# A change to a kernel

A Trainium2 kernel in raw Bass. Each change is traced through the code before it is run; then its result is given, and at the end why.

## The inputs

From the reference program:

~~~python
D_MODEL = 1024
BATCH = 1
SEQ = 256
DEPTH = 2
EPS = 1e-6
GLA_HEADS = 4
GLA_DK = 128
GLA_DV = 256
GLA_GATE_RANK = 16
GLA_GATE_TAU = 16.0
GLA_CHUNK = 64
GLA_PROJ = GLA_HEADS * (2 * GLA_DK + 2 * GLA_DV) + GLA_GATE_RANK
SWA_HEADS = 16
SWA_KV_HEADS = 4
SWA_GROUP = SWA_HEADS // SWA_KV_HEADS
SWA_HEAD_DIM = 64
SWA_WINDOW = 128
SWA_BLOCK = 128
ROT_DIM = SWA_HEAD_DIM // 4
ROPE_THETA = 500000.0
PEER_HEADS = 8
PEER_N_KEYS = 128
PEER_EXPERTS = PEER_N_KEYS * PEER_N_KEYS
PEER_TOPK = 16
PEER_QDIM = 256
PEER_BLOCK = 128
CHUNK = 64
Q_BLOCK = 128
D_FF = 4 * D_MODEL
A_HEADS = 4
A_DQK = 128
A_DV = D_MODEL // A_HEADS
B_HEADS = 8
B_NOPE = 128
B_ROPE = 64
B_VDIM = D_MODEL // B_HEADS
B_QLORA = 384
B_KVLORA = 256
ROPE_THETA_2 = 10000.0
N_A = DEPTH // 2
N_B = DEPTH - N_A
A_PROJ = A_HEADS * (2 * A_DQK + A_DV) + D_MODEL + 2 * A_HEADS
_drawn_inputs = setup_inputs
def setup_inputs(seed=0):
    out = dict(first_inputs(seed))
    for name, value in second_inputs(seed + 1).items():
        if name != "x":
            out[name + "_2"] = value
    return out
def setup_inputs(seed=0):
    import zlib
    import numpy as np
    out = dict(_drawn_inputs(seed))
    spreads = {}
    factors = {'norm_g': 3.314,
     'gla_b_g2': 4.359,
     'gla_norm_g': 7.062,
     'kv_mod_b': 6.407,
     'kv_norm_g': 8.0,
     'swa_sinks': 8.0,
     'mod_b_2': 2.682,
     'norm_g_2': 3.094,
     'a_head_norm_2': 8.0,
     'b_q_norm_2': 8.0,
     'kv_mod_b_2': 8.0,
     'kv_norm_2': 8.0,
     'kv_lora_norm_2': 8.0}
    for name, (base, spread) in spreads.items():
        noise = np.random.default_rng([zlib.crc32(name.encode()), seed]).standard_normal(out[name].shape)
        drawn = base * np.exp(spread * noise) if base else spread * noise
        out[name] = __import__('jax').numpy.asarray(drawn.astype(out[name].dtype))
    for name, factor in factors.items():
        out[name] = (out[name] * factor).astype(out[name].dtype)
    return out
~~~

## The kernel

This version passes the check below. Parts that the changes do not touch are left out, as marked.

~~~python
from contextlib import ExitStack
import numpy as np
import concourse.bass as bass
from concourse import mybir
from concourse.alu_op_type import AluOpType as ALU
ACT = mybir.ActivationFunctionType
AX = mybir.AxisListType.X
F32 = mybir.dt.float32
# ... lines 9 to 15 stand in the diff
SEQ = 256
NT = SEQ // P
EPS = 1e-6
SLAB = 2048
RING = 2
BANK = 512
NEG = -1.0e30
# ... lines 23 to 26 left out
PEER_H, KEYS, TOPK = 8, 128, 16
N_EXP = KEYS * KEYS
# ... lines 29 to 49 left out
for _name, _n in PLAN:
    for _ in range(_n):
# ... lines 52 to 91 left out
TWO_PI_B = float(np.float32(round((TWO_PI - TWO_PI_A) * 2**21) / 2**21))
TWO_PI_C = float(np.float32(TWO_PI - TWO_PI_A - TWO_PI_B))
def build(nc, io, marks):
    new_marks = {}
    with ExitStack() as ctx:
        def sb(name, shape, dt=F32):
            return ctx.enter_context(nc.sbuf_tensor(name, shape, dt))
        def sem(name):
            return ctx.enter_context(nc.semaphore(name))
# ... lines 101 to 116 left out
        gate = sb("gate", [P, KEYS * SEQ])
        ring = sb("ring", [P, RING, SLAB])
        small = sb("small", [P, 4224])
        cols = sb("cols", [P, N_COLS])
        rows = sb("rows", [P, N_ROWS_KEPT])
        subk = sb("subk", [P, 2, 2, KEYS])
# ... lines 123 to 130 left out
        iota = sb("iota", [P, P])
        band = sb("band", [P, 2 * P])
        after = sb("after", [P, 2 * P])
# ... lines 134 to 137 left out
        ps = ctx.enter_context(nc.psum_tensor("ps", [P, 8, BANK], F32))
        pos_i = sb("pos_i", [P, 4], I32)
        q_i = sb("q_i", [P, NT * 40], I32)
# ... lines 141 to 153 left out
        class Area:
            def __init__(self, buf, at=0):
                self.buf, self.at = buf, at
            def take(self, *shape):
                n = int(np.prod(shape))
                ap = self.buf[:, self.at:self.at + n]
                self.at += n
                if len(shape) == 2:
                    return ap.rearrange("p (a b) -> p a b", a=shape[0])
                if len(shape) == 3:
                    return ap.rearrange("p (a b c) -> p a b c", a=shape[0], b=shape[1])
                if len(shape) == 4:
                    return ap.rearrange("p (a b c d) -> p a b c d", a=shape[0], b=shape[1], c=shape[2])
                return ap
        def bc(ap, *shape):
            return ap.to_broadcast([P, *shape])
# ... lines 170 to 178 left out
        vector_steps, scalar_steps, tensor_steps, gpsimd_steps = (
            sem("vector_steps"), sem("scalar_steps"), sem("tensor_steps"), sem("gpsimd_steps"))
        slab_landed = [[sem(f"slab_landed{j}_{e}") for e in range(2)] for j in range(RING)]
        slab_used = sem("slab_used")
        hi_made, lo_made = sem("hi_made"), sem("lo_made")
        gate_lo_made = sem("gate_lo_made")
        hi_free, lo_free = sem("hi_free"), sem("lo_free")
        banks_free = sem("routes_banks_free")
        x_kept, x_back = sem("x_kept"), sem("x_back")
        sems = {"V": vector_steps, "A": scalar_steps, "T": tensor_steps, "G": gpsimd_steps, "S": slab_used, "L": lo_free}
        cols_landed, inputs_landed = sem("cols_landed"), sem("inputs_landed")
        c_landed, x_landed, c_kept = sem("c_landed"), sem("x_landed"), sem("c_kept")
        c_row_landed, c_loop_landed = sem("c_row_landed"), sem("c_loop_landed")
        gla_in_landed = sem("gla_inputs_landed")
        head_norm_landed = sem("head_norm_landed")
        scale_landed, shift_landed, first_mod_landed = (
            [sem(f"{q}_landed{k}") for k in range(DC)] for q in ("first_scale", "first_shift", "first_mod"))
        first_mod_used = sem("first_mod_used")
        mod_landed = [sem("mod_landed0"), sem("mod_landed1")]
        mod_used = sem("mod_used")
        strip_stored = sem("strip_stored")
        u_drained, u_copied, u_added = sem("u_drained"), sem("u_copied"), sem("u_added")
        hot_rows, hot_cols = sem("hot_rows"), sem("hot_cols")
        hot_equal = sem("hot_equal")
        mlp_drained, mlp_squared, hid_made = sem("mlp_drained"), sem("mlp_squared"), sem("hid_made")
        routes_full = sem("routes_full")
        out_written = sem("out_written")
# ... lines 206 to 208 left out
            def step(self, mark=None):
                self.n += 1
                if mark:
                    new_marks[mark] = (self.key, self.n)
                return 1
            def wait_ge(self, semaphore, value):
                if self.seen.get(id(semaphore), 0) < value:
                    self.seen[id(semaphore)] = value
                    self.eng.wait_ge(semaphore, value)
# ... lines 218 to 235 left out
        c_row = gate[:, KEYS * SEQ - D:KEYS * SEQ]
        dkv_w = gate[:, DKV_AT:DKV_AT + DKV]
        qb_rope_w = gate[:, QB_ROPE_AT:QB_ROPE_AT + QB_ROPE]
        dkv_landed, qb_rope_landed = sem("dkv_landed"), sem("qb_rope_landed")
        assert DKV_AT + DKV <= KEYS * SEQ - D and QB_ROPE_AT + QB_ROPE <= DKV_AT
        assert MLP_ROOM + 2 * DC * SEQ + 2 * (FF // P) * SEQ <= DKV_AT
        c2_row = gate[0:1, GLA_AT + DC * D + 2 * D:GLA_AT + DC * D + 3 * D]
        def c_row_load(eng, l):
            eng.dma_start(c_row, io["c_kept"][l].partition_broadcast(P)).then_inc(c_row_landed, 16)
        def c_loop_load(eng, l):
            eng.dma_start(c_loop, io["c_kept"][l].partition_broadcast(P)).then_inc(c_loop_landed, 16)
        def first_loads_sync(sp):
            sp.dma_start(c_row, io["c_rows"][0].partition_broadcast(P)).then_inc(c_landed, 16)
            sp.dma_start(c2_row, io["c_rows"][1:2]).then_inc(c_landed, 16)
            sp.dma_start(cols[:, :], io["cols"]).then_inc(cols_landed, 16)
            sp.dma_start(x[:, :, :], io["x"]).then_inc(x_landed, 16)
            for c in range(DC):
                if c == DC // 2:
                    sp.dma_start(gla_wgl, io["w_gl"]).then_inc(gla_in_landed, 16)
                    sp.dma_start(gla_wg2[0:16], io["w_g2"]).then_inc(gla_in_landed, 16)
                sp.dma_start(shift_mod[:, c, :], io["mod"][PLACE[MOD1[0] + SH1] * DC + c]).then_inc(shift_landed[c], 16)
        GLA_INPUTS = 2 * 16
        def scale_loads(eng, first, last):
            for c in range(first, last):
                eng.dma_start(first_mod[:, c, :], io["mod"][PLACE[MOD1[0] + SC1] * DC + c]).then_inc(scale_landed[c], 16)
        def inputs_gpsimd(pool):
            pool.dma_start(rows[:, :], io["rows"][0, 0:N_ROWS_KEPT].partition_broadcast(P)).then_inc(inputs_landed, 16)
            pool.dma_start(pos_i[:, :], io["pos"]).then_inc(inputs_landed, 16)
            pool.dma_start(subk[:, :, :, :], io["subk"]).then_inc(inputs_landed, 16)
            pool.dma_start(w_gates[:, :, :], io["w_gates"]).then_inc(inputs_landed, 16)
            pool.dma_start(gla_ng, io["rows"][0, ROWS["gla_norm"]:ROWS["gla_norm"] + DV].partition_broadcast(P)).then_inc(inputs_landed, 16)
# ... lines 267 to 270 left out
        def chunk_product(w, start, out, c_act=c_row):
            return nc.vector.tensor_tensor_reduce(out=w, in0=w, in1=c_act, scale=1.0, scalar=start,
                                                  op0=ALU.mult, op1=ALU.add, accum_out=out)
# ... lines 274 to 276 left out
        def first_mod_loads(pool, first, last):
            for s in range(first, last):
                for k in range(DC):
                    pool.wait_ge(first_mod_used, FIRST_CHUNKS + ((s - 3) * DC + k + 1 if s > 2 else 0))
                    pool.dma_start(first_mod[:, k, :], io["mod"][s * DC + k]).then_inc(first_mod_landed[k], 16)
# ... lines 282 to 296 left out
        def strip_loads_gpsimd(pool, l):
            def load(i, k):
                pool.dma_start(mod_slots[k % 2], io["mod"][bass.ds(i * DC + (V_FIRST[l] * DC + k), 1), :, :]
# ... lines 300 to 317 left out
        def strip_store_vector(v, l, n):
            v.eng.wait_ge(mod_used, n * DC + (l * LOOP_STRIPS * DC + DC))
            s = n + V_FIRST[l]
            nc.vector.tensor_tensor(
                modc[:, bass.ds(s, 1), :].rearrange("p a n -> p (a n)"), strip_part[:, :],
                cols[:, bass.ds(s * 8 + COLS["mod_b"], 8)], ALU.add).then_inc(strip_stored, 1)
        side_landed = [sem(f"side_landed{n}") for n in range(4)]
        side_slots = [small[:, n * D:(n + 1) * D] for n in range(4)]
        def side_loads_gpsimd(g, stage, first=0, last=None):
            for s in SIDE_STRIPS[stage][first:last]:
                for k in range(DC):
# ... lines 329 to 331 left out
                    g.eng.dma_start(side_slots[n % 4], io["mod"][PLACE[s] * DC + k]).then_inc(side_landed[n % 4], 16)
# ... lines 333 to 361 left out
        def row_store(v, name, bank, dst=row):
# ... lines 363 to 374 left out
        def stats_scalar(a, name, after, src=None, n=D, parts=NT):
# ... lines 376 to 400 left out
        def heads_var_vector(v, name, i):
            v.wait_ge(*when(f"{name}{i}.ss"))
            nc.vector.tensor_scalar(stat[:, 16 + 4 * i:20 + 4 * i], stat[:, 4 * i:4 * i + 4], 1.0 / DV, EPS,
                                    ALU.mult, ALU.add).then_inc(vector_steps, v.step(f"{name}{i}.var"))
# ... lines 405 to 425 left out
        def c_kept_gpsimd(g):
            g.wait_ge(*when("c2_act"))
            g.eng.dma_start(io["c_kept"][0:1], c_row[0:1]).then_inc(c_kept, 16)
            g.eng.dma_start(io["c_kept"][1:2], c2_row).then_inc(c_kept, 16)
# ... lines 430 to 492 left out
        def turned_vector(v, name, dst, mul=None, add=None, bank=0, chunks=DC, out=None):
# ... lines 494 to 530 left out
        def gemm_M(t, name, weights, chunks, per, width, src, ready, bank=0, last_by_tile=False):
# ... lines 532 to 665 left out
        def turned_hi_scalar(a, name, dst, bank=0):
# ... lines 667 to 670 left out
        def turned_lo_vector(v, name, dst, hi, bank=0):
# ... lines 672 to 699 left out
        def stat_col(s, kind, i, nb=0):
# ... lines 701 to 710 left out
        def tile_squares_scalar(a, name, s, x_name, between=None):
# ... lines 712 to 724 left out
        def tile_norm_scalar(a, name, x_name, between=None):
# ... lines 726 to 729 left out
        def tile_var_vector(v, name, s, i, whole):
            v.wait_ge(*when(f"{name}.ss{i}0"))
            nc.vector.tensor_scalar(stat_col(s, "var" if whole else "part", i), stat_col(s, "ss", i), 1.0 / D, EPS,
                                    ALU.mult, ALU.add).then_inc(vector_steps, v.step(f"{name}.var{i}"))
# ... lines 734 to 804 left out
        def scale_vector(v, name, dst, gain, sc):
            nc.vector.scalar_tensor_tensor(out=dst[:, :], in0=modc[:, PLACE[sc], :], scalar=1.0, in1=gain,
                                           op0=ALU.add, op1=ALU.mult).then_inc(vector_steps, v.step(f"{name}.scale"))
# ... lines 808 to 839 left out
        def constants_gpsimd(g):
# ... lines 841 to 846 left out
            nc.gpsimd.affine_select(out=ident[:, :], in_=ident[:, :], compare_op=ALU.not_equal, fill=1.0, base=0,
                                    pattern=[[-1, P]], channel_multiplier=1).then_inc(gpsimd_steps, g.step())
            for m in (band, after):
                nc.gpsimd.affine_select(out=m[:, P:], in_=m[:, P:], compare_op=ALU.is_ge, fill=NEG, base=0,
                                        pattern=[[-1, P]], channel_multiplier=1).then_inc(gpsimd_steps, g.step())
            nc.gpsimd.affine_select(out=band[:, 0:P], in_=band[:, 0:P], compare_op=ALU.is_ge, fill=NEG, base=-1,
                                    pattern=[[1, P]], channel_multiplier=-1).then_inc(gpsimd_steps, g.step())
            nc.gpsimd.affine_select(out=upper[:, :], in_=upper[:, :], compare_op=ALU.is_ge, fill=0.0, base=0,
                                    pattern=[[1, P]], channel_multiplier=-1).then_inc(gpsimd_steps, g.step())
            nc.gpsimd.memset(blockm[0:CHUNK, P + CHUNK:], NEG).then_inc(gpsimd_steps, g.step())
            nc.gpsimd.affine_select(out=gmask_f[:, :], in_=gmask_f[:, :], compare_op=ALU.is_ge, fill=0.0, base=0,
                                    pattern=[[1, P]], channel_multiplier=-1).then_inc(gpsimd_steps, g.step())
            g.wait_ge(gpsimd_steps, g.n)
            nc.gpsimd.memset(gmask_f[0:CHUNK, CHUNK:P], 0.0).then_inc(gpsimd_steps, g.step("constants"))
        def trig_vector(v):
# ... lines 862 to 883 left out
            def fold(dst):
                for cmp, lim, add in ((ALU.is_gt, TWO_PI / 2, -TWO_PI), (ALU.is_lt, -TWO_PI / 2, TWO_PI)):
                    nc.vector.tensor_scalar(qf, dst, lim, add, cmp, ALU.mult).then_inc(vector_steps, v.step())
                    v.wait_ge(vector_steps, v.n)
                    nc.vector.tensor_tensor(dst, dst, qf, ALU.add).then_inc(vector_steps, v.step())
                    v.wait_ge(vector_steps, v.n)
                nc.vector.tensor_scalar(dst, dst, 3.1415925, -3.1415925, ALU.min, ALU.max) \
# ... lines 891 to 896 left out
            nc.vector.tensor_scalar(tc, af, TWO_PI / 4, None, ALU.add).then_inc(vector_steps, v.step())
# ... lines 898 to 919 left out
        assert S1.at <= KEYS * SEQ
        v_, og = (small[:, n * NT * D:(n + 1) * NT * D].rearrange("p (a b) -> p a b", a=NT) for n in range(2))
# ... lines 922 to 1006 left out
        def gla_scalar(a):
# ... lines 1008 to 1010 left out
            def out(g):
                a.wait_ge(*when(f"gla_qk.full{g}"))
                dst = (q if g < 2 else k)[:, 2 * (g % 2):2 * (g % 2) + 2, :].rearrange("p a b -> p (a b)")
                nc.scalar.activation(dst, ps[:, g, :], ACT.Copy).then_inc(scalar_steps, a.step(f"gla_qk.out{g}"))
# ... lines 1015 to 1068 left out
        def gla_vector(v):
# ... lines 1070 to 1078 left out
            for h in range(H_GLA):
                v.wait_ge(*when(f"z.full{h // 2}"))
                nc.vector.tensor_scalar(b_[:, h, :], ps[:, 5 + h // 2, (h % 2) * SEQ:(h % 2 + 1) * SEQ],
                                        cols[:, COLS["b_g2"] + h:COLS["b_g2"] + h + 1], None, ALU.add) \
# ... lines 1083 to 1103 left out
            nc.vector.tensor_tensor_scan(b_flat, restart, en, 0.0, ALU.mult, ALU.add) \
# ... lines 1105 to 1122 left out
            nc.vector.scalar_tensor_tensor(out=qf, in0=qf, scalar=float(P) ** -0.5, in1=ep,
# ... lines 1124 to 1141 left out
            for i in range(NT):
# ... lines 1143 to 1146 left out
                nc.vector.copy_predicated(st, gmask_f.bitcast(U32).unsqueeze(1).to_broadcast([P, H_GLA, P]),
# ... lines 1148 to 1153 left out
            for n in range(NCH - 1):
                bk = 4 + 2 * (n % 2)
                v.wait_ge(*when(f"gla.kv{n}"))
                for h in range(H_GLA):
# ... lines 1158 to 1160 left out
                    else:
                        at = (n + 1) * CHUNK - 1
                        ins = nc.vector.scalar_tensor_tensor(out=state[:, n, h, :], in0=state[:, n - 1, h, :],
                                                             scalar=e_pos[:, h, at:at + 1], in1=src,
                                                             op0=ALU.mult, op1=ALU.add)
# ... lines 1166 to 1168 left out
            nc.vector.tensor_tensor(og.rearrange("p a (h e) -> p (a h) e", e=DV),
                                    og.rearrange("p a (h e) -> p (a h) e", e=DV),
                                    gla_ng.unsqueeze(1).to_broadcast([P, NT * H_GLA, DV]), ALU.mult) \
# ... lines 1172 to 1191 left out
        A = Area(small)
# ... lines 1193 to 1195 left out
        top_i = A.take(2 * PEER_H * TOPK).bitcast(U32).rearrange("p (a b) -> p a b", b=TOPK)
        cand = A.take(TOPK * TOPK)
        cand2 = A.take(TOPK * TOPK)
        c_i = A.take(HK).bitcast(U32)
        c_part = A.take(HK).bitcast(U32)
        c_pf = A.take(HK)
        match = A.take(4, TOPK, TOPK)
        s_left = cand2[:, 0:KEYS]
        assert A.at <= 4224
# ... lines 1205 to 1220 stand in the diff
            for b in range(blocks):
                tile = TILE0[weights] + b
                bk = (b // 2) % nbanks
                out = ps[:, bk, (b % 2) * SEQ:(b % 2 + 1) * SEQ]
                if b % 2 == 0:
                    for mark in free[bk]:
                        t.wait_ge(*when(mark))
# ... lines 1228 to 1251 left out
        def peer_score_tensor(t, l):
            split_gemm_T(t, f"pq{l}", f"peer_q{l}", 2 * PEER_H, hT_hi, hT_lo)
            for i in range(NT):
                for g in range(2 * PEER_H):
# ... lines 1256 to 1260 left out
                    ins = nc.tensor.matmul(ps[:, bk, (g % 4) * KEYS:(g % 4 + 1) * KEYS], peer_qT[:, g, i * P:(i + 1) * P],
# ... lines 1262 to 1320 left out
        def split_hi_scalar(a, name, i, j, e, per=4):
# ... lines 1322 to 1351 left out
        def peer_score_scalar(a, l):
# ... lines 1353 to 1402 left out
            def step(i, first=False):
                for j in range(8):
                    for e in range(2):
                        if j or not first:
                            split_hi_scalar(a, f"u{l}", i, j, e, 8)
                    if j:
                        drain(i, j - 1)
                    elif not first:
                        drain(i - 1, 7)
                    if j == 4 and isinstance(i, int) and i == 3:
                        a.wait_ge(*when(f"chosen{l}"))
                        w = e_sel[:, 2, :, :].rearrange("p a b -> p (a b)")
                        nc.scalar.activation(w, w, ACT.Exp).then_inc(scalar_steps, a.step(f"weights{l}.exp"))
# ... lines 1416 to 1431 left out
            a.eng.wait_ge(banks_free, (2 * l + 1) * GROUPS + 2)
# ... lines 1433 to 1449 left out
        def peer_choose_vector(v, l):
# ... lines 1451 to 1469 left out
            for i in range(NT):
# ... lines 1471 to 1476 left out
                for h in range(PEER_H):
                    v.wait_ge(vector_steps, v.n)
                    nc.vector.tensor_tensor(
                        cand.rearrange("p (a b) -> p a b", a=TOPK),
                        top_v[:, 2 * h, :].unsqueeze(2).to_broadcast([P, TOPK, TOPK]),
                        top_v[:, 2 * h + 1, :].unsqueeze(1).to_broadcast([P, TOPK, TOPK]), ALU.add) \
# ... lines 1483 to 1486 left out
                for part, (op, n) in enumerate(((ALU.logical_shift_right, 4), (ALU.bitwise_and, 15))):
# ... lines 1488 to 1491 left out
                    for hh in range(2):
                        cut = slice(hh * 64, hh * 64 + 64)
                        ranks = match.rearrange("p a b c -> p (a b) c")
                        nc.vector.tensor_tensor(
                            ranks, c_pf[:, cut].unsqueeze(2).to_broadcast([P, 4 * TOPK, TOPK]),
                            iota[:, 0:TOPK].unsqueeze(1).to_broadcast([P, 4 * TOPK, TOPK]), ALU.is_equal) \
# ... lines 1498 to 1500 left out
                        nc.vector.tensor_tensor(
                            match, match, ids.unsqueeze(2).to_broadcast([P, 4, TOPK, TOPK]), ALU.mult) \
                            .then_inc(vector_steps, v.step())
                        v.wait_ge(vector_steps, v.n)
                        nc.vector.tensor_reduce(e_sel[:, part, i, cut], match.rearrange("p a b c -> p (a b) c"),
                                                AX, ALU.add).then_inc(vector_steps, v.step())
# ... lines 1507 to 1509 left out
            nc.vector.tensor_copy(big.unsqueeze(2), w[:, :, 0:1]).then_inc(vector_steps, v.step())
            v.wait_ge(vector_steps, v.n)
            nc.vector.tensor_tensor(w, w, big.unsqueeze(2).to_broadcast([P, NT * PEER_H, TOPK]), ALU.subtract) \
                .then_inc(vector_steps, v.step(f"chosen{l}"))
            v.wait_ge(*when(f"weights{l}.exp"))
            nc.vector.tensor_reduce(big, w, AX, ALU.add).then_inc(vector_steps, v.step())
# ... lines 1516 to 1518 left out
            nc.vector.tensor_tensor(w, w, stat[:, 16:32].unsqueeze(2).to_broadcast([P, NT * PEER_H, TOPK]), ALU.mult) \
                .then_inc(vector_steps, v.step(f"weights{l}"))
            for i in range(NT):
                v.wait_ge(*when(f"sel{l}.turned{i}"))
                if i == 0:
                    v.wait_ge(*when(f"sel{l}.turned1"))
                for n in range(2):
# ... lines 1526 to 1534 stand in the diff
                    .then_inc(vector_steps, v.step())
                v.wait_ge(vector_steps, v.n)
                if n < W_PARTS - 1:
                    nc.vector.tensor_tensor(w_left, w_left, selT[:, 2 + n, :, 0], ALU.subtract) \
                        .then_inc(vector_steps, v.step())
                    v.wait_ge(vector_steps, v.n)
        def peer_turn_tensor(t, l):
# ... lines 1542 to 1549 left out
        def at(ap2d, i, step, off, n):
            if isinstance(i, int):
                return ap2d[:, i * step + off:i * step + off + n]
            return ap2d[:, bass.ds(i * step + off, n)]
        def routes_group_vector(v, p, i, j, first):
            r = j % 2
            if not (first and j < 2 and p == 0):
                v.eng.wait_ge(routes_full, i * 8 + (p * GROUPS + j - 1))
# ... lines 1558 to 1564 stand in the diff
                    ap = selT[:, m, 64 * i + 8 * j:64 * i + 8 * j + 8, :]
                else:
                    ap = selT[:, m, bass.ds(i * 64 + 8 * j, 8), :]
                return ap.unsqueeze(2).to_broadcast([P, GROUP, n // PAIR, PAIR])
            equal = pairs(hot_r[r][0])
            nc.vector.tensor_tensor(equal, of_key((p % 2) * HALF, HALF), of_token(0, HALF),
                                    ALU.is_equal).then_inc(hot_equal, 1)
            nc.vector.tensor_tensor(pairs(hot_c[r]), of_key(0, KEYS), of_token(1, KEYS),
                                    ALU.is_equal).then_inc(hot_cols, 1)
            v.eng.wait_ge(hot_equal, i * 8 + (p * GROUPS + j + 1))
            for m in reversed(range(W_PARTS)):
                ins = nc.vector.tensor_tensor(pairs(hot_r[r][m]), equal, of_token(2 + m, HALF), ALU.mult)
            ins.then_inc(hot_rows, 1)
        def routes_merge_vector(v, p, i, j):
            v.eng.wait_ge(routes_full, i * 8 + (p * GROUPS + j + 1))
            gv = gate[:, :].rearrange("p (n t) -> p n t", t=SEQ)[:, (p % 2) * HALF:(p % 2 + 1) * HALF, :]
            if isinstance(i, int):
# ... lines 1582 to 1589 stand in the diff
            p = 2 * l + odd
            routes_group_vector(v, p, i, j, first)
            if first and j == 0 and not odd:
                v.eng.wait_ge(lo_made, TILE0[name] + TILES // 2)
            for e in range(2):
                split_lo_vector(v, name, i, j + (0 if odd else 32), e)
            if first and j == 1:
# ... lines 1597 to 1603 left out
        def u_sum_vector(v, l, i, j):
# ... lines 1605 to 1607 left out
            nc.vector.tensor_tensor(u, u, ps[:, bank:bank + 2, SEQ:2 * SEQ], ALU.add).then_inc(u_added, 1)
# ... lines 1609 to 1661 left out
        def routes_group_tensor(t, n_group, r):
            t.eng.wait_ge(hot_rows, n_group + 1)
            t.eng.wait_ge(hot_cols, n_group + 1)
            t.eng.wait_ge(banks_free, n_group + 1)
            for n in range(8):
                for m in range(W_PARTS):
                    ins = nc.tensor.matmul(ps[:, 5 + r % 2, n * HALF:(n + 1) * HALF], hot_c[r % 2][:, n, :],
                                           hot_r[r % 2][m][:, n, :], start=(m == 0), stop=(m == W_PARTS - 1))
# ... lines 1670 to 1754 left out
        def peer_out_scalar(a, l):
# ... lines 1756 to 1762 left out
            for first, last in ((1, 4), (4, 8)):
                a.eng.wait_ge(banks_free, (2 * l + 1 + first // 4) * GROUPS + 2)
# ... lines 1765 to 1781 left out
        def rope_vector(v, buf, i, half, off, tmp):
            heads = buf.shape[1]
            x1, x2 = buf[:, :, 0:half], buf[:, :, half:2 * half]
            s, c = (trig[:, n, i, off:off + half].unsqueeze(1).to_broadcast([P, heads, half]) for n in range(2))
# ... lines 1786 to 1788 left out
            for dst, a, b in zip(t4, (x1, x2, x2, x1), (c, s, c, s)):
                nc.vector.tensor_tensor(dst, a, b, ALU.mult).then_inc(vector_steps, v.step())
            v.wait_ge(vector_steps, v.n)
            nc.vector.tensor_tensor(x1, t4[0], t4[1], ALU.subtract).then_inc(vector_steps, v.step())
            nc.vector.tensor_tensor(x2, t4[2], t4[3], ALU.add).then_inc(vector_steps, v.step())
        def copy_scalar(a, name, dsts, bank, func=ACT.Copy, width=BANK):
            for n, dst in enumerate(dsts):
                a.wait_ge(*when(f"{name}.full{n}"))
                nc.scalar.activation(dst, ps[:, bank(n), 0:width], func) \
# ... lines 1798 to 1843 left out
        def turn_shares_tensor(t, at_, i, first, last):
            nm = at_.name
            flat = at_.prob[i].rearrange("p h k -> p (h k)")
            for g in range(first, last):
# ... lines 1848 to 1851 left out
                for n in range(4):
                    ins = nc.tensor.transpose(ps[:, bk, n * P:(n + 1) * P],
                                              flat[:, (4 * g + n) * P:(4 * g + n + 1) * P], ident[:, :])
# ... lines 1855 to 1876 left out
        def softmax_vector(v, at_, dst, scale, mask, sinks, in_waits, ahead=4):
            nm, H = at_.name, at_.heads
            def logits(i, part):
                per = at_.groups[i] // 2
                for g in range(part * per, (part + 1) * per):
# ... lines 1882 to 1884 left out
                    nc.vector.scalar_tensor_tensor(
                        out=at_.prob[i][:, hs, :],
                        in0=ps[:, at_.bank["s", i, g], :].rearrange("p (h k) -> p h k", k=n), scalar=scale,
                        in1=mask(i).unsqueeze(1).to_broadcast([P, at_.per[i], n]), op0=ALU.mult, op1=ALU.add) \
# ... lines 1889 to 1904 left out
            def shares(i):
                st = at_.st[:, i]
                v.wait_ge(*when(f"{nm}.p{i}.{at_.groups[i] - 1}"))
                if sinks is not None:
                    v.wait_ge(*when(f"{nm}.sink{i}"))
                    nc.vector.tensor_tensor(st[:, DEN, 0:H], st[:, DEN, 0:H], st[:, EX, 0:H], ALU.add) \
# ... lines 1911 to 1923 left out
            attended_vector(v, at_, dst, 0, in_waits[0:2])
            probT_vector(v, at_, 1, at_.groups[1] // 2, at_.groups[1])
            shares(1)
            attended_vector(v, at_, dst, 1, in_waits[2:4])
# ... lines 1928 to 1939 left out
        def probT_vector(v, at_, i, first, last):
            nm = at_.name
            flat = at_.probT[i].rearrange("p h k -> p (h k)")
# ... lines 1943 to 1946 left out
        def attended_vector(v, at_, dst, i, in_waits):
# ... lines 1948 to 2219 left out
        def mlstm_vector(v):
# ... lines 2221 to 2297 left out
            def shares(i):
                st = mls.st[:, i]
                nc.vector.tensor_reduce(st[:, DEN, 0:4], mls.prob[i], AX, ALU.add).then_inc(vector_steps, v.step())
# ... lines 2301 to 2400 left out
            def step(i):
                for j in range(4):
                    t.eng.wait_ge(hid_made, i * 4 + (l * 16 + j + 1))
                    if (i, j) == (MLP_STEPS - 1, 3):
                        last_slab(8 * i + 2 * j)
                        continue
                    for e in range(2):
                        tile = TILE0[f"ffn2_{l}"] + 2 * j + e
                        c0 = 2 * j + e
                        t.eng.wait_ge(hi_made, i * 8 + (tile + 1))
                        for w, h in kinds:
                            if w is split_lo:
                                t.eng.wait_ge(lo_made, i * 8 + (tile + 1))
                            for nb in range(2):
                                for n in range(NT):
                                    ins = product(i == 0 and c0 == 0, e, w, h, 8 * i + c0, n, nb)
                                    if w is split_lo and nb == 0 and n == 0:
                                        ins.then_inc(hi_free, 1)
                        ins.then_inc(lo_free, 1)
# ... lines 2420 to 2460 left out
            def step(i):
                for j in range(4):
                    for e in range(2):
                        split_hi_scalar(a, f"ffn1_{l}", i, j, e)
                    if j:
                        drain(i, j - 1)
                    else:
                        drain(i - 1, 3)
# ... lines 2469 to 2497 left out
        def mlp_vector(v, l):
# ... lines 2499 to 2507 left out
            def squares(i, j):
                h = hid[:, j, :]
                hi, lo = (part[:, bass.ds(i * 8 + 2 * j, 2), :].rearrange("p a b -> p (a b)")
# ... lines 2511 to 2527 left out
            def step(i):
                for j in range(4):
                    less(i, j, 0)
                    less(i, j, 1)
                    if j:
                        squares(i, j - 1)
                    else:
                        squares(i - 1, 3)
                    if l == 0 and (i, j) != (MLP_STEPS - 1, 3):
                        n = 4 * (i - 1) + j
                        side_chunks_vector(v, "ff_0", n, n + 1)
# ... lines 2539 to 2605 left out
        def lora_vector(v, name, dst, at_, bank, n):
            v.wait_ge(*when(f"{name}.ss"))
            nc.vector.tensor_scalar(stat[:, 16 + at_:18 + at_], stat[:, at_:at_ + 2], 1.0 / n, EPS, ALU.mult, ALU.add) \
# ... lines 2609 to 2612 left out
            for i in range(NT):
                nc.vector.tensor_scalar(dst[:, i, 0:n], ps[:, bank + i, 0:n], stat[:, 48 + at_ + i:49 + at_ + i], None,
# ... lines 2615 to 2638 left out
        def mla_vector(v):
# ... lines 2640 to 2650 left out
            for i in range(NT):
                rope_vector(v, ckv[:, i, LORA_KV:].unsqueeze(1), i, ROT2, ROT1, tmp_m)
            v.wait_ge(vector_steps, v.n)
            for i in range(NT):
                nc.vector.tensor_copy(k_r[:, i, :].rearrange("p (a b) -> p a b", a=2),
                                      ckv[:, i, LORA_KV:].unsqueeze(1).to_broadcast([P, 2, ROPE])) \
# ... lines 2657 to 2666 left out
            softmax_vector(v, mla, o_m, float(NOPE + ROPE) ** -0.5,
# ... lines 2668 to 2710 left out
        def _(sp):
# ... lines 2712 to 2724 left out
            for k, (a, end, tiles) in enumerate(spans):
                for s in (a, a + 1):
                    for e in range(2):
                        if k:
                            before, _, tiles_before = spans[k - 1]
                            sp.wait_ge(*used_up(before, tiles_before, s - RING - before, e))
                        sp.dma_start(ring[:, s % RING, halves[e]], io["stream"][s, :, halves[e]]) \
                            .then_inc(slab_landed[s % RING][e], 16)
                if a == START["qa"]:
                    sp.wait_ge(*when("f2_0.full3"))
                    sp.dma_start(qb_rope_w, io["qb_rope"][:, :]).then_inc(qb_rope_landed, 16)
                if end - a > 4:
                    with sp.Fori(1, (end - a) // RING) as i:
                        for j in range(RING):
                            for e in range(2):
                                sp.wait_ge(*used_up(a, tiles, i * RING + (j - RING), e))
                                sp.dma_start(ring[:, (a + j) % RING, halves[e]],
                                             io["stream"][bass.ds(i * RING + (a + j), 1), :, halves[e]]
                                             .rearrange("a p n -> (a p) n")) \
                                    .then_inc(slab_landed[(a + j) % RING][e], 16)
                for s in range(a + ((end - a) // RING * RING if end - a > 4 else RING), end):
                    for e in range(2):
                        sp.wait_ge(*used_up(a, tiles, s - RING - a, e))
                        sp.dma_start(ring[:, s % RING, halves[e]], io["stream"][s, :, halves[e]]) \
                            .then_inc(slab_landed[s % RING][e], 16)
            for i in range(NT):
                for nb in range(2):
                    sp.wait_ge(*when(f"f2_1.x{i}{nb}"))
                    sp.dma_start(io["out"][:, i, half(nb)], x[:, i, half(nb)]).then_inc(out_written, 16)
            sp.wait_ge(out_written, 64)
        @block.gpsimd
        def _(pool):
            g = Steps(pool, "G")
            constants_gpsimd(g)
# ... lines 2759 to 2777 stand in the diff
            pool.wait_ge(first_mod_used, FIRST_CHUNKS - 4)
            inputs_gpsimd(pool)
            first_mod_loads(pool, 2, FIRST_STRIPS - 1)
            for l in range(2):
                for i in range(NT):
                    for nb in range(2):
                        g.wait_ge(*when(f"{('gla_out', 'swa_out')[l]}.x{i}{nb}"))
                        pool.dma_start(io["x_kept"][:, i, half(nb)], x[:, i, half(nb)]).then_inc(x_kept, 16)
# ... lines 2786 to 2793 left out
                for i in range(NT):
                    pool.dma_start(kept[:, i, :], io["x_kept"][:, i, :]).then_inc(x_back, 16)
# ... lines 2796 to 2798 left out
            pool.dma_start(dkv_w, io["dkv"][:, :]).then_inc(dkv_landed, 16)
# ... lines 2800 to 2802 left out
        def _(act):
# ... lines 2804 to 2820 left out
        def _(dve):
# ... lines 2822 to 2833 left out
        def _(pe):
# ... lines 2835 to 2844 left out
def pack(inputs):
    f = np.float32
    def T(w):
        k, n = w.shape
        b = w.reshape(k // P, P, n // P, P).transpose(2, 1, 0, 3).reshape(n // P, P, -1)
        per = 4 if k == LORA_Q else SLAB // b.shape[2]
        b = b.reshape(n // P // per, per, P, -1).transpose(0, 2, 1, 3).reshape(n // P // per, P, -1)
        return fill(b)
    def M(w, per):
        k, n = w.shape
        return fill(w.reshape(k // P // per, per, P, n).transpose(0, 2, 1, 3).reshape(k // P // per, P, -1))
    def fill(b):
        out = np.zeros((b.shape[0], P, SLAB), f)
        out[:, :, :b.shape[2]] = b
# ... lines 2859 to 2865 left out
    order = [8 * (c // 4) + c % 4 + 4 * j for c in range(8) for j in range(2)]
# ... lines 2867 to 2886 left out
    for name, n in PLAN:
        assert parts[name].shape[0] == n, name
# ... lines 2889 to 2894 left out
    mod_b = np.concatenate([vec(g[n], 8) for n in ("mod_b", "kv_mod_b", "mod_b_2", "kv_mod_b_2")], axis=1)
    mod_b = mod_b.reshape(P, STRIPS, 8)[:, ORDER].reshape(P, -1)
    colv = np.concatenate([
        mod_b, vec(g["norm_g"], 8), vec(g["kv_norm_g"], 8), vec(g["final_norm_g"], 8),
        vec(g["norm_g_2"], 8), vec(g["kv_norm_2"], 8), vec(g["gla_b_g2"], 4), vec(g["b_q_norm_2"], 3),
        vec(g["kv_lora_norm_2"], 2)], axis=1)
# ... lines 2901 to 2904 left out
    pos = np.concatenate([g["positions"].reshape(NT, P).T, g["positions_2"].reshape(NT, P).T], axis=1)
    def chunked(w):
        return w.reshape(w.shape[0] // P, P, -1).transpose(1, 0, 2)
# ... lines 2908 to 2917 left out
def kernel(**inputs):
    import concourse.bacc as bacc
    from concourse.bass_utils import run_bass_kernel_spmd
    arrays = pack(inputs)
    marks = {}
    for _ in range(2):
        nc = bacc.Bacc("TRN2", target_bir_lowering=False, num_devices=1)
        io = {name: nc.dram_tensor(f"in_{name}", a.shape, mybir.dt.from_np(a.dtype), kind="ExternalInput").ap()
# ... lines 2926 to 2932 stand in the diff
    out = r.results[0]["out_x"]
    return np.ascontiguousarray(np.asarray(out).transpose(1, 0, 2)).reshape(1, SEQ, D)
~~~

## The check

Each version is built for the chip and then run in the instruction-level simulator with its race detector on. The run must end, and the outputs must be finite and agree with the reference within bounds. A version can fail by a data race, a semaphore race, a deadlock, NaN or inf, wrong values, a read of memory that it has not written, or a refusal by the build. The simulator fills memory that was never written with NaN and refuses most reads of bytes that still belong to an earlier tile.

## Change 1, to the kernel above

~~~diff
--- before.py
+++ after.py
@@ -9,7 +9,7 @@
 I32 = mybir.dt.int32
 U32 = mybir.dt.uint32
 F32R = mybir.dt.float32r
-BF16 = mybir.dt.bfloat16
+FP16 = mybir.dt.float16
 P = 128
 D = 1024
 DC = D // P
@@ -1205,16 +1205,16 @@
         B = Area(small)
         HALF = KEYS // 2
         GROUP = 8
-        W_PARTS = 3
-        def take_bf16(*shape):
+        W_PARTS, W_SCALE = 2, float(2 ** 15)
+        def take_fp16(*shape):
             n = int(np.prod(shape))
-            ap = B.take(n // 2).bitcast(BF16)
+            ap = B.take(n // 2).bitcast(FP16)
             return ap.rearrange("p (a b) -> p a b", a=shape[0]) if len(shape) == 2 else ap
         PAIR = 2
-        selT = take_bf16(2 + W_PARTS, SEQ * PAIR).rearrange("p n (t q) -> p n t q", q=PAIR)
-        keys_bf = take_bf16(1, KEYS)[:, 0, :]
-        hot_c = [take_bf16(GROUP, KEYS) for _ in range(2)]
-        hot_r = [[take_bf16(GROUP, HALF) for _ in range(W_PARTS)] for _ in range(2)]
+        selT = take_fp16(2 + W_PARTS, SEQ * PAIR).rearrange("p n (t q) -> p n t q", q=PAIR)
+        keys_half = take_fp16(1, KEYS)[:, 0, :]
+        hot_c = [take_fp16(GROUP, KEYS) for _ in range(2)]
+        hot_r = [[take_fp16(GROUP, HALF) for _ in range(W_PARTS)] for _ in range(2)]
         w_left = B.take(SEQ)
         assert B.at <= 4224
         def split_gemm_T(t, name, weights, blocks, hi, lo, nbanks=4, source=None):
@@ -1526,9 +1526,9 @@
                     nc.vector.tensor_copy(selT[:, n, i * P:(i + 1) * P, :],
                                           ps[:, 4 + i, n * P:(n + 1) * P].unsqueeze(2).to_broadcast([P, P, PAIR])) \
                         .then_inc(vector_steps, v.step(f"selT{l}"))
-                nc.vector.tensor_copy(w_left[:, i * P:(i + 1) * P], ps[:, 4 + i, 2 * P:3 * P]) \
+                nc.vector.tensor_scalar(w_left[:, i * P:(i + 1) * P], ps[:, 4 + i, 2 * P:3 * P], W_SCALE, None, ALU.mult) \
                     .then_inc(vector_steps, v.step(f"selT{l}"))
-            nc.vector.tensor_copy(keys_bf, iota[:, :]).then_inc(vector_steps, v.step())
+            nc.vector.tensor_copy(keys_half, iota[:, :]).then_inc(vector_steps, v.step())
             v.wait_ge(vector_steps, v.n)
             for n in range(W_PARTS):
                 nc.vector.tensor_copy(selT[:, 2 + n, :, :], w_left.unsqueeze(2).to_broadcast([P, SEQ, PAIR])) \
@@ -1558,7 +1558,7 @@
             def pairs(ap):
                 return ap.rearrange("p t (k q) -> p t k q", q=PAIR)
             def of_key(k0, n):
-                return keys_bf[:, k0:k0 + n].rearrange("p (k q) -> p k q", q=PAIR).unsqueeze(1) \
+                return keys_half[:, k0:k0 + n].rearrange("p (k q) -> p k q", q=PAIR).unsqueeze(1) \
                     .to_broadcast([P, GROUP, n // PAIR, PAIR])
             def of_token(m, n):
                 if isinstance(i, int):
@@ -1582,8 +1582,9 @@
                 dst = gv[:, :, 64 * i + 8 * j:64 * i + 8 * j + 8]
             else:
                 dst = gv[:, :, bass.ds(i * 64 + 8 * j, 8)]
-            nc.vector.tensor_tensor(dst, dst, ps[:, 5 + j % 2, :].rearrange("p (t n) -> p n t", t=8),
-                                    ALU.mult).then_inc(banks_free, 1)
+            nc.vector.scalar_tensor_tensor(out=dst, in0=ps[:, 5 + j % 2, :].rearrange("p (t n) -> p n t", t=8),
+                                           scalar=1.0 / W_SCALE, in1=dst, op0=ALU.mult, op1=ALU.mult) \
+                .then_inc(banks_free, 1)
         STRIP_CHUNKS = [[0], [1], [2], [3, 4], [5], [6], [7], []]
         def routed_slab_vector(v, name, l, i, j, first):
             odd = name[0] == "v"
@@ -2759,19 +2760,6 @@
             for free_at_first in (hi_free, lo_free, banks_free, u_added):
                 pool.sem_inc(free_at_first, 2)
             pool.sem_inc(strip_stored, 1)
-            zd, sd, gz = sem("zd"), sem("sd"), sem("gz")
-            nc.gpsimd.memset(small[:, 0:2048], 0.0).then_inc(gz, 1)
-            nc.gpsimd.iota(small[:, 2100:2104].bitcast(I32), [[16384, 4]], base=0, channel_multiplier=1).then_inc(gz, 1)
-            nc.gpsimd.memset(small[:, 2200:2204], 1.0).then_inc(gz, 1)
-            pool.wait_ge(gz, 3)
-            for q in range(16):
-                pool.dma_start(io["route"][:, q * 2048:(q + 1) * 2048], small[:, 0:2048]).then_inc(zd, 16)
-            pool.wait_ge(zd, 256)
-            flat = io["route"].rearrange("a (b c) -> (a b) c", c=1)
-            for q in range(4):
-                pool.indirect_dma_start(out=flat, out_offset=bass.IndirectOffsetOnAxis(ap=small[:, 2100 + q:2101 + q].bitcast(U32), axis=0),
-                    in_=small[:, 2200 + q:2201 + q], in_offset=None, compute_op=ALU.add).then_inc(sd, 16)
-            pool.wait_ge(sd, 4 * 16)
             pool.wait_ge(x_landed, 16)
             scale_loads(pool, DC // 2, DC)
             c_kept_gpsimd(g)
@@ -2926,7 +2914,6 @@
               for name, a in arrays.items()}
         io["out"] = nc.dram_tensor("out_x", (P, NT, D), F32, kind="ExternalOutput").ap()
         io["c_kept"] = nc.dram_tensor("c_kept", (2, D), F32, kind="Internal").ap()
-        io["route"] = nc.dram_tensor("route", (P, 32768), F32, kind="Internal").ap()
         io["x_kept"] = nc.dram_tensor("x_kept", (P, NT, D), F32, kind="Internal").ap()
         marks = build(nc, io, marks)
     r = run_bass_kernel_spmd(nc, [{f"in_{name}": a for name, a in arrays.items()}], core_ids=[0])
~~~

### Trace

**Step 1. The hunks, in order.**
- Module constant: `BF16` goes and `FP16` arrives.
- `W_PARTS` 3 to 2, new `W_SCALE` = 2^15. `take_fp16` allocates `selT`, `keys_half`, `hot_c`, `hot_r`, `w_left` in area B over `small`.
- `peer_choose_vector`: `w_left` is filled from PSUM banks 4 and 5 by `tensor_scalar` times 2^15, and the key copy is renamed.
- `of_key` reads `keys_half`.
- `routes_merge_vector`: `scalar_tensor_tensor` on bank 5 or 6 and `gate`, with 1/2^15, incrementing `banks_free`.
- The Pool block: `zd`, `sd`, `gz`, the writes to `small`, the DMAs to `route` and their waits are removed.
- `io["route"]` is removed.

**Step 2. Names.** Is an old name still used? The printed uses of `BF16`, `take_bf16` and `keys_bf` were the helper, four allocations, the copy and `of_key`; all are renamed. Lines left out cannot be searched. `route`, `zd`, `sd` and `gz` appear in print only inside the removed block and the removed declaration.

**Step 3. Area B by hand, in fp32 words.** Before: `selT` 5*512/2 = 1280, keys 64, `hot_c` 2*8*128/2 = 1024, `hot_r` 6*8*64/2 = 1536, `w_left` 256, total 4160. After: `selT` 4*512/2 = 1024 at [0,1024), keys [1024,1088), `hot_c` [1088,2112), `hot_r` 4*256 = 1024 at [2112,3136), `w_left` [3136,3392). The assertion against 4224 holds. All fp16 starts are word-aligned.

**Step 4. Do the moved offsets land on area A data still in use?** Area A aliases the same `small`. `w_left` now covers [3136,3392) instead of [3904,4160). Before its first write, Vector does `v.wait_ge(*when(f"sel{l}.turned{i}"))`, and for i = 0 also waits for `turned1`. Both turnings depend on the final weights, so the choosing scratch (`cand`, `match`, `c_pf`) is finished: the weights step follows their reductions through `v.wait_ge(vector_steps, v.n)` and the Exp handshake. The transposes that read `e_sel` are done for both tiles before anything in B is written. The first write to `selT` reaches word 511 and to `w_left` word 3136, both after that point. If any other engine reads `small` at this time, the old layout already covered [0,4160), and the new one is a subset of those bytes. Each remaining instruction of Vector that accesses area B still sits at the same program point.

**Step 5. First read of each B buffer.** `selT[:, 0]` and `[:, 1]` are written for i = 0 and 1 by `tensor_copy`. Slots 2 and 3 are written in the n loop, n = 0 and 1. `of_token(2 + m, HALF)` with m in {1, 0} reads slots 3 and 2; the highest index is 3 in a four-slot tensor. `keys_half` is written by the copy from `iota`, then `v.wait_ge(vector_steps, v.n)`. `hot_r[r][m]` exists for m = 0, 1, and the tensor loop `for m in range(W_PARTS)` reads just these. No slot is read unwritten.

**Step 6. The splitting loop.** n = 0: slot 2 = fp16(w_left), wait, `W_PARTS - 1` = 1 so the subtraction runs, wait. n = 1: slot 3 = fp16(rest), wait, no subtraction. The new `tensor_scalar` writes precede the first read by the wait after the `keys_half` copy, because each carries a `vector_steps` increment counted by `v.step`. The shorter loop has fewer steps, but values come from `v.n` and marks are rebuilt by the two `build` passes.

**Step 7. Range and precision.** Could 2^15 overflow fp16? The weights are Exp of logit minus maximum, reduced over TOPK, then multiplied by `stat[:, 16:32]`. Lines 1516 to 1518, which form that factor, are left out; the printed shape is a softmax, with a weight near 1 at most. Then the scaled value is about 32768, below 65504. Fp16 keeps 11 bits: the first rest is at most 8, and the second part keeps 11 more, leaving about 2^-22 relative. For tiny weights the subnormal step 2^-24 divided by 2^15 is an absolute error near 2^-39. Keys 0 to 127 and the 0/1 masks are exact, so `is_equal` gives the same mask. A product of 1.0 with a part is exact.

**Step 8. The group loop.** For j = 0, `equal = hot_r[0][0]` is written with `hot_equal`, then `hot_c[0]`, then the wait for `i*8 + p*GROUPS + 1`. m = 1 reads `equal` and writes `hot_r[0][1]`; m = 0 reads `equal` and overwrites it in place. Is m = 1's read safe from m = 0's write, and its output covered by the single increment on the last instruction? ScalarE, VectorE and GpSimdE queues are strict FIFO in the Trainium skill's PSUM page. The VectorE page warns about read-after-write without a semaphore, and m = 0 reads nothing that m = 1 wrote; it is silent on an overwrite of what m = 1 reads, but the kernel before the change, which passes, has the same in-place overwrite. The unincremented m = 1 output is read by TensorE only after m = 0 finishes behind it. For j = 7 the roles are r = 1; the guard is `routes_full` at `i*8 + p*GROUPS + 6`, so group j-2, the last user of that slot, has finished its matmuls. A middle trip, j = 4, waits for 3 past the base, with slot 0 last used by j = 2.

**Step 9. The matmuls.** Both operands are fp16 now: K = 128, stationary 128 columns, moving 64. Outputs n*64 to n*64+63 fill bank 5 or 6 exactly, 512 fp32. `start=(m == 0)`, `stop=(m == 1)`: each n group closes before the next opens, so a later start clearing bits in the bank loses nothing already summed. A sum of up to 128 terms stays small for fp32.

**Step 10. The merge.** `in0` is one PSUM tensor viewed [P, 64, 8], `in1` and `out` are the same `gate` slice [P, 64, 8], fp32. Only one tensor input is in PSUM, which is the limit for VectorE. The result is (route * 2^-15) * gate: the scaling is undone once and is an exact power of two. With symbolic i, `bass.ds` appears in both `in1` and `out`, as it did for the old instruction. Identical in-place patterns advance together. `.then_inc(banks_free, 1)` is kept, so TensorE's wait for `n_group + 1` and ScalarE's counts are unchanged. Is the factor consistent everywhere? Outside the splitting loop, `selT` slots 2 and up reach only `hot_r`, then these banks, then this merge, in the printed lines.

**Step 11. Removed Pool block.** The waits removed are `gz` 3, `zd` 256 and `sd` 64; all guard the block's own writes. Neighbours are `pool.sem_inc(strip_stored, 1)` before and `pool.wait_ge(x_landed, 16)` after, and both stay. Could a later DMA have leaned on the delay? `scale_loads` writes `first_mod`, behind the kept wait; the input loads sit behind `first_mod_used`. Did some reader need the zeros in `small`? `v_`, `og` and the side slots are views with their own producers, and zeros there would carry no meaning. The kernel is left with fewer accesses to `small`.

**Step 12. Weighing.** No certain fault appears. The remaining risks are a leftover `BF16` in an unseen line and the unseen normalisation factor. The riskiest new access is the scaled fp16 weight path ending in the merge; `scalar=1.0 / W_SCALE` closes its value, and the waits on `sel{l}.turned{i}` and `turned1` close the moved bytes. The forecast is a pass.

Verdict before the run: it passes the check (chance of passing: 90 in 100).

### Result

The version passed the check. It also gave the right result on a Trainium2 chip.

## Why change 1 passed

A near version failed with a data race:

~~~text
RaceCondition: Single-core race (core 0)
READ(route) without proper synchronization with prior op WRITE(route) that updates sd to 16, but this READ only waited on sd >= 0. Both are SDMA packets (numbered per (queue, engine) ring, over the whole run, in the order their producers registered them): prior is packet #16 on SWDGE queue 0 (qPoolDynamic) engine 0; current is packet #17 on SWDGE queue 0 (qPoolDynamic) engine 0: same ring (engine 0), but no packet from #16 up to (not including) #17 carries DMB, and a bit on the later packet itself orders nothing before it. Remedy: DMB on the earlier packet (or one between them) if the producer [cut]
[cut]
~~~

From that version to this one (the hunks that bear on the fault; 2 others are left out):

~~~diff
--- before.py
+++ after.py
@@ -1206,14 +1206,14 @@
         HALF = KEYS // 2
         GROUP = 8
-        W_PARTS = 3
-        def take_bf16(*shape):
+        W_PARTS, W_SCALE = 2, float(2 ** 15)
+        def take_fp16(*shape):
             n = int(np.prod(shape))
-            ap = B.take(n // 2).bitcast(BF16)
+            ap = B.take(n // 2).bitcast(FP16)
             return ap.rearrange("p (a b) -> p a b", a=shape[0]) if len(shape) == 2 else ap
         PAIR = 2
-        selT = take_bf16(2 + W_PARTS, SEQ * PAIR).rearrange("p n (t q) -> p n t q", q=PAIR)
-        keys_bf = take_bf16(1, KEYS)[:, 0, :]
-        hot_c = [take_bf16(GROUP, KEYS) for _ in range(2)]
-        hot_r = [[take_bf16(GROUP, HALF) for _ in range(W_PARTS)] for _ in range(2)]
+        selT = take_fp16(2 + W_PARTS, SEQ * PAIR).rearrange("p n (t q) -> p n t q", q=PAIR)
+        keys_half = take_fp16(1, KEYS)[:, 0, :]
+        hot_c = [take_fp16(GROUP, KEYS) for _ in range(2)]
+        hot_r = [[take_fp16(GROUP, HALF) for _ in range(W_PARTS)] for _ in range(2)]
         w_left = B.take(SEQ)
         assert B.at <= 4224
@@ -1527,7 +1527,7 @@
                                           ps[:, 4 + i, n * P:(n + 1) * P].unsqueeze(2).to_broadcast([P, P, PAIR])) \
                         .then_inc(vector_steps, v.step(f"selT{l}"))
-                nc.vector.tensor_copy(w_left[:, i * P:(i + 1) * P], ps[:, 4 + i, 2 * P:3 * P]) \
+                nc.vector.tensor_scalar(w_left[:, i * P:(i + 1) * P], ps[:, 4 + i, 2 * P:3 * P], W_SCALE, None, ALU.mult) \
                     .then_inc(vector_steps, v.step(f"selT{l}"))
-            nc.vector.tensor_copy(keys_bf, iota[:, :]).then_inc(vector_steps, v.step())
+            nc.vector.tensor_copy(keys_half, iota[:, :]).then_inc(vector_steps, v.step())
             v.wait_ge(vector_steps, v.n)
             for n in range(W_PARTS):
@@ -1583,6 +1583,7 @@
             else:
                 dst = gv[:, :, bass.ds(i * 64 + 8 * j, 8)]
-            nc.vector.tensor_tensor(dst, dst, ps[:, 5 + j % 2, :].rearrange("p (t n) -> p n t", t=8),
-                                    ALU.mult).then_inc(banks_free, 1)
+            nc.vector.scalar_tensor_tensor(out=dst, in0=ps[:, 5 + j % 2, :].rearrange("p (t n) -> p n t", t=8),
+                                           scalar=1.0 / W_SCALE, in1=dst, op0=ALU.mult, op1=ALU.mult) \
+                .then_inc(banks_free, 1)
         STRIP_CHUNKS = [[0], [1], [2], [3, 4], [5], [6], [7], []]
         def routed_slab_vector(v, name, l, i, j, first):
@@ -2760,17 +2761,4 @@
                 pool.sem_inc(free_at_first, 2)
             pool.sem_inc(strip_stored, 1)
-            zd, sd, gz = sem("zd"), sem("sd"), sem("gz")
-            nc.gpsimd.memset(small[:, 0:2048], 0.0).then_inc(gz, 1)
-            nc.gpsimd.iota(small[:, 2100:2104].bitcast(I32), [[16384, 4]], base=0, channel_multiplier=1).then_inc(gz, 1)
-            nc.gpsimd.memset(small[:, 2200:2204], 1.0).then_inc(gz, 1)
-            pool.wait_ge(gz, 3)
-            for q in range(16):
-                pool.dma_start(io["route"][:, q * 2048:(q + 1) * 2048], small[:, 0:2048]).then_inc(zd, 16)
-            pool.wait_ge(zd, 256)
-            flat = io["route"].rearrange("a (b c) -> (a b) c", c=1)
-            for q in range(2):
-                pool.indirect_dma_start(out=flat, out_offset=bass.IndirectOffsetOnAxis(ap=small[:, 2100 + 0:2101 + 0].bitcast(U32), axis=0),
-                    in_=small[:, 2200 + q:2201 + q], in_offset=None, compute_op=ALU.add).then_inc(sd, 16)
-            pool.wait_ge(sd, 2 * 16)
             pool.wait_ge(x_landed, 16)
             scale_loads(pool, DC // 2, DC)
@@ -2927,5 +2915,4 @@
         io["out"] = nc.dram_tensor("out_x", (P, NT, D), F32, kind="ExternalOutput").ap()
         io["c_kept"] = nc.dram_tensor("c_kept", (2, D), F32, kind="Internal").ap()
-        io["route"] = nc.dram_tensor("route", (P, 32768), F32, kind="Internal").ap()
         io["x_kept"] = nc.dram_tensor("x_kept", (P, NT, D), F32, kind="Internal").ap()
         marks = build(nc, io, marks)
~~~

The numerically delicate place is the weight path, now two fp16 parts instead of three bf16 parts. `w_left` is filled times `W_SCALE`, so a weight of at most 1 becomes at most 32768, inside fp16 range. Two 11-bit parts keep roughly 22 bits. The merge multiplies by `scalar=1.0 / W_SCALE`, an exact power of two, once per product. The waits before and after the splitting loop are unchanged.

The near version's fault lies elsewhere, in the Pool block that this version deletes together with `route`. There, `for q in range(2)` issued two accumulating indirect DMAs, both with `small[:, 2100 + 0:2101 + 0]` as offsets. They add into the same elements of `route`, and only `pool.wait_ge(sd, 2 * 16)` followed both. The message names exactly this: a READ of `route` after a WRITE that updates `sd` to 16, waited on as `sd >= 0`, on one Pool ring. The deciding rule comes from the message and from the Trainium skill's DMA page: an accumulate reads its destination and writes it later, and a shared ring does not order two of them.

The kernel before the change used `2100 + q` with iota step 16384, so its four scatters hit disjoint elements. With the block gone, no DMA touches `route`.

The trace in hindsight. The forecast was right. Steps 7, 10 and 11 decided it: range, the scale undone once, and a self-contained Pool block whose waits guarded only its own writes. Step 11 never looked at whether the four scatters shared elements; with the block removed nothing hung on it.

Step 4 is false in "The first write to `selT` reaches word 511": the first write (slot 0, 128 tokens times 2 halves) ends at word 127, and slots 0 and 1 together end at 511. The conclusion stands. Step 1 is false in listing `w_left` among the buffers that `take_fp16` allocates: it is `B.take(SEQ)`, which stays fp32. Step 3 counts it rightly as 256 words, and the splitting loop needs it in fp32 to hold the rest.

Steps 2, 4 and 7 rested on left-out lines: leftover names, the turnings' dependence on the final weights, and the normalising factor. The pass settles a leftover name that would break the build, and values on these inputs.

To carry over. When two accumulating scatter DMAs target one DRAM tensor, compute their offset sets and look for a semaphore wait between them if the sets meet. When weights move to scaled fp16 parts, check the largest scaled value, the bits the parts keep, and that the scale is undone exactly once.
